# A change to a kernel

A Trainium2 kernel in Tile. Each change is traced through the code before it is run; then its result is given, and at the end why.

## The inputs

From the reference program:

~~~python
D_MODEL = 1024
BATCH = 1
SEQ = 512
DEPTH = 1
GRID_W = 64
CTX_LEN = 256
HEAD_DIM = 64
ATTN_HEADS = 8
ATTN_KV_HEADS = 2
GQA_GROUP = ATTN_HEADS // ATTN_KV_HEADS
RET_HEADS = 8
ATTN_WIDTH = ATTN_HEADS * HEAD_DIM
KV_WIDTH = ATTN_KV_HEADS * HEAD_DIM
RET_WIDTH = RET_HEADS * HEAD_DIM
MIX_WIDTH = ATTN_WIDTH + RET_WIDTH
IN_PROJ_WIDTH = ATTN_WIDTH + 2 * KV_WIDTH + 4 * RET_WIDTH
SPLITS = (ATTN_WIDTH, ATTN_WIDTH + KV_WIDTH, ATTN_WIDTH + 2 * KV_WIDTH,
          ATTN_WIDTH + 2 * KV_WIDTH + RET_WIDTH, ATTN_WIDTH + 2 * KV_WIDTH + 2 * RET_WIDTH,
          ATTN_WIDTH + 2 * KV_WIDTH + 3 * RET_WIDTH)
FFN_HIDDEN = -(-8 * D_MODEL // (3 * 256)) * 256
N_MOD = 6
QBLOCK = 128
RET_CHUNK = 128
ROPE_BASE = 10000.0
ATTN_SCALE = HEAD_DIM ** -0.5
EPS = 1e-6
N_MIXERS = 2
N_HY_LAYERS = (DEPTH + N_MIXERS - 1) // N_MIXERS
N_ML_LAYERS = DEPTH // N_MIXERS
SHORT_W = 3
HY_EMB_BANDS = 16
HY_EMB_DIM = 1 + 2 * HY_EMB_BANDS
HY_FILTER_WIDTH = 64
ML_HEADS = 4
def setup_inputs(seed=0):
    out = dict(first_inputs(seed))
    for name, value in second_inputs(seed + 1).items():
        if name != "x":
            out[name + "_2"] = value
    return out
def setup_inputs(seed=0):
    import zlib
    import numpy as np
    out = dict(_drawn_inputs(seed))
    spreads = {}
    factors = {'g_post_mix': 3.685,
     'g_pre_ffn': 2.929,
     'g_post_ffn': 3.753,
     'q_norm_g': 8.0,
     'k_norm_g': 8.0,
     'mod_b_2': 3.708,
     'norm_g_2': 8.0,
     'final_g_2': 19.845,
     'hy_b_in_2': 8.0,
     'hy_sc_b_2': 8.0,
     'hy_f_b1_2': 8.0,
     'hy_f_b2_2': 8.0,
     'hy_f_b3_2': 7.363,
     'hy_freq_2': 8.0,
     'hy_b_out_2': 200.0,
     'ffn_conv_b_2': 58.98}
    for name, (base, spread) in spreads.items():
        noise = np.random.default_rng([zlib.crc32(name.encode()), seed]).standard_normal(out[name].shape)
        drawn = base * np.exp(spread * noise) if base else spread * noise
        out[name] = jnp.asarray(drawn.astype(out[name].dtype))
    for name, factor in factors.items():
        out[name] = (out[name] * factor).astype(out[name].dtype)
    return out
~~~

## The kernel

This version passes the check below. Parts that the changes do not touch are left out, as marked.

~~~python
import math
from contextlib import ExitStack
import numpy as np
import concourse.bass as bass
from concourse import mybir
from concourse.masks import make_identity
F32 = mybir.dt.float32
F32R = mybir.dt.float32r
AF = mybir.ActivationFunctionType
ALU = mybir.AluOpType
AX = mybir.AxisListType
PSUM = bass.MemoryType.PSUM
DRAM = bass.MemoryType.DRAM
D = 1024
N = 512
NCTX = 256
KD = 8
FH = 2816
EPS = 1e-6
C1 = 6.28125
C2 = 2.0 * math.pi - C1
MAGIC = 12582912.0
PI_LO = 3.1415925
NT4 = 28
NFR = 5
FOFF = 0
FA = lambda i: 2 if i < 35 else 0
NEND = 6*17-12-70+2
NT2 = 12
PARTS1 = ((0, 6), (6, 11))
PARTS2 = ((0, 6), (6, 11))
def build(ctx, tc, d):
    nc = tc.nc
    V, A, G, PE = nc.vector, nc.scalar, nc.gpsimd, nc.tensor
    uid = [0]
    def nm(s):
        uid[0] += 1
        return f"{s}_{uid[0]}"
    const = ctx.enter_context(tc.tile_pool(name="const", bufs=1))
    tmp = ctx.enter_context(tc.tile_pool(name="tmp", bufs=2))
    dram = ctx.enter_context(tc.tile_pool(name="dram", bufs=1, space=DRAM))
    psp = ctx.enter_context(tc.tile_pool(name="psp", bufs=2, space=PSUM))
    def t4(shape, dt=F32):
        return tmp.tile(shape, dt, tag="t4", name=nm("t4"), bufs=NT4)
    def t2(shape, dt=F32):
        return tmp.tile(shape, dt, tag="t2", name=nm("t2"), bufs=NT2)
    def sm(shape, dt=F32):
        return tmp.tile(shape, dt, tag="sm", name=nm("sm"), bufs=12)
    def pa2():
        return psp.tile([128, 2, 512], F32, tag="pa", name=nm("pa"), bufs=2)
    def pb():
        return psp.tile([128, 512], F32, tag="pb", name=nm("pb"), bufs=3)
    def pg():
        return psp.tile([128, 512], F32, tag="pg", name=nm("pg"), bufs=1)
    def f(ap):
        return ap.bitcast(F32)
    def split(hi, lo, src):
        A.activation(hi, src, AF.Copy)
        V.tensor_tensor(lo, src, f(hi), op=ALU.subtract)
    def wload(view, shape, own=True):
        raw = tmp.tile(shape, F32, tag="raw", name=nm("raw"), bufs=4)
        nc.sync.dma_start(out=raw, in_=view)
        if own:
            hi = tmp.tile(shape, F32R, tag="hi", name=nm("hi"), bufs=4)
            lo = tmp.tile(shape, F32R, tag="lo", name=nm("lo"), bufs=4)
        else:
            hi, lo = t4(shape, F32R), t4(shape, F32R)
        split(hi, lo, raw)
        return hi, lo
    def mm3(ps, pairs, start=True, stop=True):
        ops = ([(a, c) for a, b, c, e in pairs] + [(a, e) for a, b, c, e in pairs]
               + [(b, c) for a, b, c, e in pairs])
        for i, (l, r) in enumerate(ops):
            PE.matmul(ps, l, r, start=start and i == 0, stop=stop and i == len(ops) - 1)
    def bcl(a, n):
        return a.rearrange("p (m o) -> p m o", o=1).to_broadcast([a.shape[0], a.shape[1], n])
    def hchunks(n):
        his, los = [], []
        for _ in range(n):
            a = t4([128, 2, 512], F32R)
            his.append(a[:, 0])
            los.append(a[:, 1])
        return his, los
    ident = const.tile([128, 128], F32, name="ident")
    make_identity(nc, ident)
    mhalf = const.tile([128, 8], F32, name="mhalf")
    G.memset(mhalf, -0.5)
    def rstd(out, ms):
        G.tensor_scalar(out, ms, 1.0, EPS, op0=ALU.mult, op1=ALU.add)
        G.tensor_tensor(out, out, mhalf[:, :out.shape[-1]], op=ALU.pow)
    tabs = {}
    def load_tabs(i0, i1):
        raws = {}
        for i in range(i0, i1):
            raws[i] = t2([128, 4, 128])
            nc.sync.dma_start(out=raws[i], in_=d["k_tab"][:, 4 * i:4 * i + 4])
        return raws
    def split_tabs(raws):
        for i, raw in raws.items():
            hl = t4([128, 2, 4, 128], F32R)
            split(hl[:, 0], hl[:, 1], raw)
            tabs[i] = hl
    def tb(i):
        return tabs[i // 4][:, 0, i % 4], tabs[i // 4][:, 1, i % 4]
    def load_tok(src, eng=None):
        t = t4([128, 1024])
        (eng or nc.sync).dma_start(out=t, in_=src)
        return t
    vrows = t2([128, 4, 128])
    nc.sync.dma_start(out=vrows, in_=d["p_rows"].rearrange("(b p) e -> p b e", p=128))
    cols = const.tile([128, 512], F32, name="cols")
# ... lines 112 to 115 left out
    def col(key, i=0, w=1):
        return cols[:, _ROWS[key] + i:_ROWS[key] + i + w]
# ... lines 118 to 120 left out
    sel12 = const.tile([12, 12, 32], F32, name="sel12")
    V.tensor_copy(sel12, ident[:12, :12].rearrange("p (a o) -> p a o", o=1).to_broadcast([12, 12, 32]))
    cm = const.tile([128, 2, 8, 32], F32, name="cm")
    V.memset(cm, 0.0)
    csl = const.tile([128, 24], F32, name="csl")
# ... lines 126 to 129 left out
    modc = const.tile([128, 2, 48], F32, name="modc")
    modcc = const.tile([128, 16], F32, name="modcc")
    msave = dram.tile([2, 12, 512], F32, name="msave")
    def fr(shape):
        return tmp.tile(shape, F32, tag="fr", name=nm("fr"), bufs=NFR)
    def mod_round(blk, r):
        w = d["w_mod"] if blk == 0 else d["mod_w_2"]
        ps = pg()
        for h in range(2):
            for k in range(8):
                o = 2048 * r + 1024 * h
                if blk + r > 0:
                    raws = [fr([128, 512]) for _ in range(2)]
                    for g in range(2):
                        nc.sync.dma_start(out=raws[g], in_=w[128 * k:128 * k + 128, o + 512 * g:o + 512 * g + 512])
                else:
                    n = 8 * h + k
                    raw = t4([128, 1024]) if n > 11 else tmp.tile([128, 1024], F32, tag=("raw", "hi", "lo")[n % 3],
                                                                  name=nm("raw"), bufs=4)
                    nc.sync.dma_start(out=raw, in_=w[128 * k:128 * k + 128, o:o + 1024])
                    raws = [raw[:, 0:512], raw[:, 512:1024]]
                for g in range(4):
                    PE.matmul(ps[32 * g:32 * g + 32, 256 * h:256 * h + 256], cm[:, blk, k],
                              raws[g // 2][:, 256 * (g % 2):256 * (g % 2) + 256], start=k == 0, stop=False,
                              tile_position=(0, 32 * g))
                if k == 7:
                    if h == 0:
                        br = fr([12, 512])
                        nc.sync.dma_start(out=br, in_=d["b_mod"] if blk == 0 else d["mod_b_2"])
                    for g in range(4):
                        PE.matmul(ps[32 * g:32 * g + 32, 256 * h:256 * h + 256], sel12[:, 4 * r + 2 * h + g // 2],
                                  br[:, 256 * (g % 2):256 * (g % 2) + 256], start=False, stop=True,
                                  tile_position=(0, 32 * g))
                if blk + r > 0 or n % 2 == 1:
                    yield
        ms = fr([128, 512])
        V.tensor_copy(ms, ps)
        pt = pg()
        for q in range(4):
            PE.transpose(pt[:, 128 * q:128 * q + 128], ms[:, 128 * q:128 * q + 128], ident)
        src = pt.rearrange("p (h q g e) -> p h g q e", h=2, q=2, g=4)
        def put(dst, j):
            for h in range(2):
                V.tensor_copy(dst[:, 8 * h:8 * h + 8].rearrange("p (g q) -> p g q", g=4), src[:, h, :, :, j])
        put(modc[:, blk, 16 * r:16 * r + 16], 0)
        if blk == 0 and r == 0:
            put(modcc, 1)
        if r > 0:
            for h in range(2):
                dst = msave[blk, 4 * r + 2 * h:4 * r + 2 * h + 2].rearrange("a (b e) -> (a b) e", b=2)
                nc.sync.dma_start(out=dst, in_=ms[0:128:32, 256 * h:256 * h + 256])
        yield
    def make_gate(blk, i, gpost):
        dst = t4([128, 1024])
        src = msave[blk, 2 * i:2 * i + 2].rearrange("a e -> (a e)")
        nc.sync.dma_start(out=dst, in_=src.partition_broadcast(128))
        if gpost is not None:
            G.tensor_tensor(dst, dst, gpost, op=ALU.mult)
        return dst
    scol = const.tile([128, 5, 8], F32, name="scol")
    def make_scale(i, sc, gk, g0=0):
        V.scalar_tensor_tensor(scol[:, i], sc, 1.0, col(gk, g0, 8), op0=ALU.add, op1=ALU.mult)
    wor = []
    def load_wor(ch2):
        t = t4([128, 2, 512])
        for h in range(2):
            src = d["hy_f_wout_2"].rearrange("k (w n) -> k w n", w=2)[:, :, 512 * ch2:512 * ch2 + 512]
            nc.sync.dma_start(out=t[64 * h:64 * h + 64], in_=src)
        wor.append(t)
# ... lines 199 to 201 left out
    negt = const.tile([128, 4], F32, name="negt")
# ... lines 203 to 207 left out
    for _ in range(6):
# ... lines 209 to 231 left out
        V.tensor_scalar(kq, kq, MAGIC, None, op0=ALU.subtract)
# ... lines 233 to 245 left out
    kspec = dram.tile([128, 4, 4, 2, 256], F32, name="kspec")
    ones = const.tile([128, 32], F32, name="ones")
    V.memset(ones, 1.0)
    FC = [0, 1, 2, 3]
    FCN = {2: 4, 3: 5}
    FS = [6, 7, 8, 9]
    FSN = {2: 10, 3: 11}
    def fwd_terms(part, name):
        base, neg = (FC, FCN) if part == 0 else (FS, FSN)
        r0 = 0 if name[0] == "P" else 1
        r1 = r0 + 2
        return [(base[r0], r0), (neg[r1] if name[1:] else base[r1], r1)]
    sinv = const.tile([128, 8], F32, name="sinv")
    f_ab, f_in = {}, {}
    def filter_in(q):
        wo = t4([128, 2, 2, 256], F32R)
        split(wo[:, 0], wo[:, 1], wor[q // 2][:, :, 256 * (q % 2):256 * (q % 2) + 256])
        win_ = t4([128, 4, 256])
        for r in range(4):
            A.activation(win_[:, r], delta[:, 256 * q:256 * q + 256], AF.Exp, scale=negt[:, r:r + 1])
        f_in[q] = wo, win_
# ... lines 267 to 300 left out
    def filter_dft(q):
        ab = f_ab.pop(q)
        kb = [t4([128, 2, 2, 256]) for _ in range(2)]
        def tr(ps, part, tpart, name):
            mm3(ps, [(tb(ti)[0], tb(ti)[1], ab[r][:, 0, part], ab[r][:, 1, part]) for ti, r in fwd_terms(tpart, name)])
        for i, (pn_, qn_) in enumerate((("P", "Q"), ("P'", "Q'"))):
# ... lines 307 to 314 left out
            else:
                A.activation(qs_[:, 0:256], ps[:, 1, 0:256], AF.Copy)
                A.activation(qs_[:, 256:512], ps[:, 1, 256:512], AF.Copy, scale=-1.0)
            for n, op in enumerate((ALU.add, ALU.subtract)):
                V.tensor_tensor(kb[n][:, i].rearrange("p a e -> p (a e)"), ps[:, 0], qs_, op=op)
        for n in range(2):
            nc.sync.dma_start(out=kspec[:, q, 2 * n:2 * n + 2], in_=kb[n])
    for _ in first:
        pass
    make_scale(0, modc[:, 0, 8:16], "g_pre_mix")
    make_scale(1, modcc[:, 8:16], "g_pre_mix")
    def fillers():
        yield from mod_round(0, 1)
        yield from mod_round(0, 2)
        make_scale(2, modc[:, 0, 32:40], "g_pre_ffn")
        for r in range(3):
            yield from mod_round(1, r)
        make_scale(3, modc[:, 1, 8:16], "norm_g", 0)
        make_scale(4, modc[:, 1, 32:40], "norm_g", 8)
        yield
    filler = fillers()
    def fill(n=1):
        with tc.high_priority(offset=-FOFF):
            for _ in range(n):
                next(filler, None)
    class NormT:
        def __init__(self, scale, bias, hi, lo):
            self.scale, self.bias, self.hi, self.lo, self.xh = scale, bias, hi, lo, {}
        def tile(self, t, src, keep=True):
            ss = sm([128, 2])
            xn = t4([128, 1024]) if keep else src
            junk = tmp.tile([128, 1024], F32, tag="junk", name=nm("junk"), bufs=1)
            A.activation(junk, src, AF.Square, scale=1.0 / 32, accum_out=ss[:, 0:1])
            rstd(ss[:, 1:2], ss[:, 0:1])
            V.tensor_scalar(xn, src, ss[:, 1:2], None, op0=ALU.mult)
            self.xh[t] = xn
# ... lines 351 to 368 left out
    for _ in range(4):
# ... lines 370 to 382 left out
    for t in range(2):
        ntc.tile(t, tok_in["ctx", t], keep=False)
    h_hi, h_lo = hchunks(8)
    nt = NormT(scol[:, 0], modc[:, 0, 0:8], h_hi, h_lo)
    for t in range(4):
        nt.tile(t, tok_in["x", t], keep=False)
# ... lines 389 to 393 left out
    pbc = const.tile([128, 144], F32, name="pbc")
    nc.sync.dma_start(out=pbc, in_=d["p_bcast"].partition_broadcast(128))
    qkg = pbc[:, 0:128].rearrange("p (a e) -> p a e", a=2)
    ropeg = t4([128, 2, 2, 4, 64])
    for s in range(2):
        for e in range(2):
            G.tensor_tensor(ropeg[:, s, e], rope[:, e],
                            qkg[:, s].rearrange("p (o e) -> p o e", o=1).to_broadcast([128, 4, 64]), op=ALU.mult)
    rpos = const.tile([128, 4], F32, name="rpos")
    nc.sync.dma_start(out=rpos, in_=d["k_rpos"])
    lg = const.tile([128, 2, 8], F32, name="lg")
    A.activation(lg, pbc[:, 128:144].rearrange("p (a e) -> p a e", a=2), AF.Exp)
    V.tensor_scalar(lg, lg, -1.0, None, op0=ALU.mult)
    qdec = const.tile([128, 8, 2], F32, name="qdec")
    kdec = const.tile([128, 8, 2], F32, name="kdec")
    for i in range(2):
        A.activation(qdec[:, :, i], lg[:, i], AF.Exp, scale=rpos[:, i:i + 1])
        A.activation(kdec[:, :, i], lg[:, i], AF.Exp, scale=rpos[:, 2 + i:3 + i])
    V.tensor_scalar(kdec, kdec, 0.125, None, op0=ALU.mult)
    cdec = const.tile([128, 8], F32, name="cdec")
    for i in range(2):
        s = slice(64 * i, 64 * i + 64)
        A.activation(cdec[s], lg[s, i], AF.Exp, scale=128.0)
    dm = t2([128, 4, 128])
    nc.sync.dma_start(out=dm, in_=d["k_dist"])
    mask = t4([128, 8, 128])
# ... lines 420 to 425 left out
    win = d["w_in"].rearrange("(k p) n -> p k n", p=128)
    def proj(c0, w, toks):
        out = {}
        big = [pa2(), pa2()]
        for t in toks:
            out[t] = pb() if t in ("c0", "c1") else big[t // 2][:, t % 2]
        ks = 1024 // w
        for k0 in range(0, 8, ks):
            wh, wl = wload(win[:, k0:k0 + ks, c0:c0 + w], [128, ks, w])
            for t in toks:
                xh, xl, u = (c_hi, c_lo, int(t[1])) if t in ("c0", "c1") else (h_hi, h_lo, t)
                s = slice(128 * u, 128 * u + 128)
                mm3(out[t][:, :w], [(xh[k0 + k][:, s], xl[k0 + k][:, s], wh[:, k], wl[:, k]) for k in range(ks)],
                    start=k0 == 0, stop=k0 + ks == 8)
        return out
    def stage(ps, w):
        st_ = [t4([128, 2, w]) for _ in range(2)]
        for t in ORD:
            A.activation(st_[t // 2][:, t % 2], ps[t][:, :w], AF.Copy)
        for t in range(4):
            ps[t] = st_[t // 2][:, t % 2]
    ORD = (0, 3, 1, 2)
    def rope_apply(out, src, cosb, sinb, nh):
        s3 = src.rearrange("p (h e) -> p h e", h=nh)
        bc = lambda a: a.rearrange("p (o e) -> p o e", o=1).to_broadcast([128, nh, 64])
        a = t2([128, nh, 64])
        b = t2([128, nh, 64])
        V.tensor_tensor(a, s3, bc(cosb), op=ALU.mult)
        V.tensor_tensor(b, s3, bc(sinb), op=ALU.mult)
        G.tensor_tensor(out[:, :, 0:32], a[:, :, 0:32], b[:, :, 32:64], op=ALU.subtract)
        G.tensor_tensor(out[:, :, 32:64], b[:, :, 0:32], a[:, :, 32:64], op=ALU.add)
    def T4(dst, src_of, eng=None):
        pt = pb()
        for c in range(4):
            PE.transpose(pt[:, 128 * c:128 * c + 128], src_of(c), ident)
        A.activation(dst, pt.rearrange("p (c e) -> p c e", c=4), AF.Copy)
    ALLT = ["c0", "c1", 0, 1, 2, 3]
# ... lines 463 to 468 left out
    kT = [t4([128, 4, 256]) for _ in range(2)]
# ... lines 470 to 473 left out
    kfb = {}
# ... lines 475 to 496 left out
    for ta, tb_, steps in (("c0", "c1", (0, 1)), (0, 3, (2,)), (1, 2, (3, 4))):
        for t in (ta, tb_):
            ps = pk[t]
            kfb[t] = t4([128, 8, 2, 64])
            if t in ("c0", "c1"):
                for i in range(2):
                    V.tensor_tensor(kfb[t][:, :, i], ps.rearrange("p (h e) -> p h e", h=8), bcl(kdec[:, :, i], 64), op=ALU.mult)
            else:
                kn = t2([128, 8, 64])
                rope_apply(kn, ps, rope[:, 0, t], rope[:, 1, t], 8)
                for i in range(2):
                    G.tensor_tensor(kfb[t][:, :, i], kn, bcl(kdec[:, :, i], 64), op=ALU.mult)
                T4(kT[t // 2][:, :, 128 * (t % 2):128 * (t % 2) + 128],
                   lambda c: kn[:, 2 * c:2 * c + 2].rearrange("p h e -> p (h e)"))
        for i, s in enumerate(steps):
            state_step(s, ta if i == 0 else tb_, tb_ if i == 0 else ta)
    pq = proj(768, 512, [0, 1, 2, 3])
    stage(pq, 512)
    qn, qT, qfT = {}, {}, {}
    for t in range(4):
        qn_ = t2([128, 8, 64])
        rope_apply(qn_, pq[t], rope[:, 0, t], rope[:, 1, t], 8)
        qT[t] = t2([128, 4, 128])
        T4(qT[t], lambda c: qn_[:, 2 * c:2 * c + 2].rearrange("p h e -> p (h e)"))
        qfb = t4([128, 8, 2, 64])
        for i in range(2):
            G.tensor_tensor(qfb[:, :, i], qn_, bcl(qdec[:, :, i], 64), op=ALU.mult)
        qfT[t] = t4([128, 8, 128])
        for hh in range(2):
            T4(qfT[t][:, 4 * hh:4 * hh + 4], lambda c: qfb[:, 4 * hh + c].rearrange("p i e -> p (i e)"))
    rhl = [t4([128, 2, 4, 128], F32R) for _ in range(4)]
    r_hi = [lambda t, c=c: rhl[t][:, 0, c] for c in range(4)]
    r_lo = [lambda t, c=c: rhl[t][:, 1, c] for c in range(4)]
    pg_ = proj(2304, 512, [0, 1, 2, 3])
    sgate = [t4([128, 2, 512]) for _ in range(2)]
    for t in range(4):
        A.activation(sgate[t // 2][:, t % 2], pg_[t], AF.Silu)
    ams, pos = {}, {}
    def r_score(t):
        am = t4([128, 8, 128])
        for hh in range(2):
            pt = pb()
            for c in range(4):
                p0 = 64 * hh
                PE.matmul(pt[:, 128 * c:128 * c + 128], kT[t // 2][p0:p0 + 64, c, 128 * (t % 2):128 * (t % 2) + 128],
                          qT[t][p0:p0 + 64, c], start=True, stop=True)
            V.tensor_tensor(am[:, hh:8:2], pt.rearrange("p (c e) -> p c e", c=4), mask[:, hh:8:2], op=ALU.mult)
        ams[t] = am
    def r_out(t):
        po = pb()
        for h in range(8):
            s = slice(64 * h, 64 * h + 64)
            PE.matmul(po[:, s], ams[t][:, h], vr[t // 2][:, t % 2, s], start=True, stop=False)
            PE.matmul(po[:, s], qfT[t][:, h], stn(t)[:, s], start=False, stop=True)
        o3 = po.rearrange("p (h e) -> p h e", h=8)
        mu = sm([128, 3, 8])
        V.tensor_reduce(mu[:, 0], o3, axis=AX.X, op=ALU.add)
        V.tensor_scalar(mu[:, 0], mu[:, 0], 1.0 / 64, None, op0=ALU.mult)
        oc = t2([128, 8, 64])
        V.tensor_tensor(oc, o3, bcl(mu[:, 0], 64), op=ALU.subtract)
        sq = t2([128, 8, 64])
        A.activation(sq, oc, AF.Square, scale=0.125)
        V.tensor_reduce(mu[:, 1], sq, axis=AX.X, op=ALU.add)
        rstd(mu[:, 2], mu[:, 1])
        sg = sgate[t // 2][:, t % 2]
        G.tensor_tensor(oc, oc, bcl(mu[:, 2], 64), op=ALU.mult)
        V.tensor_tensor(sg, sg, oc.rearrange("p h e -> p (h e)"), op=ALU.mult)
    def r_trans(t):
        sg = sgate[t // 2][:, t % 2]
        pt = pb()
        for c in range(4):
            PE.transpose(pt[:, 128 * c:128 * c + 128], sg[:, 128 * c:128 * c + 128], ident)
        hl = rhl[t]
        p3 = pt.rearrange("p (c e) -> p c e", c=4)
        A.activation(hl[:, 0], p3, AF.Copy)
        V.tensor_tensor(hl[:, 1], p3, f(hl[:, 0]), op=ALU.subtract)
# ... lines 573 to 575 left out
    kvs = t4([128, 4, 256])
    for t in range(4):
        A.activation(kvs[:, t], pkv[t][:, :256], AF.Copy)
    kvc = t2([128, 2, 256])
    for i in range(2):
        A.activation(kvc[:, i], pkv[ALLT[i]][:, :256], AF.Copy)
    def akv(src, t0, n):
        k4 = src[:, :, 0:128].rearrange("p t (h e) -> p t h e", h=2)
        ss = sm([128, 2, 8])
        sq = t2([128, 4, 128])[:, 0:n]
        A.activation(sq, src[:, :, 0:128], AF.Square, scale=0.125)
        V.tensor_reduce(ss[:, 0, 0:2 * n], sq.rearrange("p t (h e) -> p (t h) e", h=2), axis=AX.X, op=ALU.add)
        rstd(ss[:, 1, 0:2 * n], ss[:, 0, 0:2 * n])
        kn = t2([128, 4, 2, 64])[:, 0:n]
        rs = ss[:, 1, 0:2 * n]
        if t0 == 0:
            V.tensor_tensor(kn, k4, qkg[:, 1].rearrange("p (t h e) -> p t h e", t=1, h=1).to_broadcast([128, n, 2, 64]),
                            op=ALU.mult)
        else:
            bc = lambda e: ropeg[:, 1, e].rearrange("p t (h e) -> p t h e", h=1).to_broadcast([128, 4, 2, 64])
            a = t2([128, 4, 2, 64])
            b = t2([128, 4, 2, 64])
            V.tensor_tensor(a, k4, bc(0), op=ALU.mult)
            V.tensor_tensor(b, k4, bc(1), op=ALU.mult)
            G.tensor_tensor(kn[:, :, :, 0:32], a[:, :, :, 0:32], b[:, :, :, 32:64], op=ALU.subtract)
            G.tensor_tensor(kn[:, :, :, 32:64], b[:, :, :, 0:32], a[:, :, :, 32:64], op=ALU.add)
        kf = t2([128, 8, 64])[:, 0:2 * n]
        V.tensor_tensor(kf, kn.rearrange("p t h e -> p (t h) e"), bcl(rs, 64), op=ALU.mult)
        for t in range(n):
            kk = t2([128, 2, 2, 2, 64], F32R)
            kt = kf[:, 2 * t:2 * t + 2]
            A.activation(kk[:, :, 0], kt.rearrange("p h (o e) -> p h o e", o=1).to_broadcast([128, 2, 2, 64]), AF.Copy)
            V.tensor_tensor(kk[:, :, 1], kt.rearrange("p h (o e) -> p h o e", o=1).to_broadcast([128, 2, 2, 64]),
                            f(kk[:, :, 0]), op=ALU.subtract)
            pt = pb()
            for g in range(2):
                for l in range(2):
                    o = 256 * g + 128 * l
                    PE.transpose(pt[:, o:o + 128], f(kk[:, g, l]).rearrange("p i e -> p (i e)"), ident)
            u = t0 + t
            for g in range(2):
                A.activation(akT[g][u // 3][:, :, 128 * (u % 3):128 * (u % 3) + 128],
                             pt[:, 256 * g:256 * g + 256].rearrange("p (l e) -> p l e", l=2), AF.Copy)
            vps = src[:, t, 128:256].rearrange("p (h e) -> p h e", h=2)
            va = av[u // 3][:, u % 3]
            A.activation(va[:, :, 0:64], vps, AF.Copy)
            V.tensor_tensor(va[:, :, 64:128], vps, f(va[:, :, 0:64]), op=ALU.subtract)
    r_score(0)
    r_score(1)
    r_out(0)
    r_score(2)
    r_out(1)
    r_score(3)
    r_out(2)
    r_trans(0)
    r_out(3)
    r_trans(1)
    akv(kvc, 0, 2)
    r_trans(2)
    akv(kvs, 2, 4)
    r_trans(3)
    fill(12)
    aqT = [t4([128, 2, 512], F32R) for _ in range(4)]
    paq = proj(0, 512, [0, 1, 2, 3])
    stage(paq, 512)
    def aq(t):
        ps = paq[t]
        ss = sm([128, 2, 8])
        sq = t2([128, 512])
        A.activation(sq, ps, AF.Square, scale=0.125)
        V.tensor_reduce(ss[:, 0], sq.rearrange("p (h e) -> p h e", h=8), axis=AX.X, op=ALU.add)
        rstd(ss[:, 1], ss[:, 0])
        qn_ = t2([128, 8, 64])
        rope_apply(qn_, ps, ropeg[:, 0, 0, t], ropeg[:, 0, 1, t], 8)
        qf = t2([128, 8, 64])
        V.tensor_tensor(qf, qn_, bcl(ss[:, 1], 64), op=ALU.mult)
        qs = t4([128, 8, 128], F32R)
        A.activation(qs[:, :, 0:64], qf, AF.Copy)
        V.tensor_tensor(qs[:, :, 64:128], qf, f(qs[:, :, 0:64]), op=ALU.subtract)
        for hh in range(2):
            pt = pb()
            for c in range(4):
                PE.transpose(pt[:, 128 * c:128 * c + 128], f(qs[:, 4 * hh + c]), ident)
            for c2 in range(2):
                A.activation(aqT[2 * hh + c2][:, :, 128 * t:128 * t + 128],
                             pt[:, 256 * c2:256 * c2 + 256].rearrange("p (c e) -> p c e", c=2), AF.Copy)
    for t in range(4):
        aq(t)
    def rowvec(key):
        t = t4([128, 1024])
        nc.sync.dma_start(out=t, in_=d[key].partition_broadcast(128))
        return t
# ... lines 668 to 671 left out
    def a_score(h, qh, u):
        g, t = h // 4, 2 * qh + u
        s2 = pa2()
        for kh in range(2):
            for l in range(2):
                PE.matmul(s2[:, kh, 0:384], aqT[h // 2][:, h % 2, 128 * t:128 * t + 128], akT[g][kh][:, l],
                          start=l == 0, stop=l == 1)
        mx = sm([128, 4])
        V.tensor_reduce(mx[:, 0:1], s2[:, :, 0:384], axis=AX.XY, op=ALU.max)
        V.tensor_scalar(mx[:, 1:2], mx[:, 0:1], -0.125, None, op0=ALU.mult)
        pn = t4([128, 2, 384])
        A.activation(pn, s2[:, :, 0:384], AF.Exp, bias=mx[:, 1:2], scale=0.125, accum_out=mx[:, 2:3])
        V.reciprocal(mx[:, 3:4], mx[:, 2:3])
        G.tensor_scalar(pn, pn, mx[:, 3:4], 1.0, op0=ALU.mult, op1=ALU.mult)
        pns[h, qh, u] = pn
    def a_trans(h, qh, u):
        if u == 0:
            pTs[h, qh] = [[t4([128, 3, 256], F32R) for _ in range(2)] for _ in range(2)]
        pT = pTs[h, qh]
        pn = pns.pop((h, qh, u))
        for kh in range(2):
            pt = pb()
            for c in range(3):
                PE.transpose(pt[:, 128 * c:128 * c + 128], pn[:, kh, 128 * c:128 * c + 128], ident)
            p3 = pt[:, :384].rearrange("p (c e) -> p c e", c=3)
            o = slice(128 * u, 128 * u + 128)
            A.activation(pT[kh][0][:, :, o], p3, AF.Copy)
            V.tensor_tensor(pT[kh][1][:, :, o], p3, f(pT[kh][0][:, :, o]), op=ALU.subtract)
    def a_out(h, qh):
        pT = pTs.pop((h, qh))
        if h % 2 == 0 and qh == 0:
            att[h // 2] = t2([128, 512])
        po = pb()[:, 0:256]
        n = 0
        for i in range(2):
            for kc in range(6):
                PE.matmul(po, av[kc // 3][:, kc % 3, h // 4], pT[kc // 3][i][:, kc % 3], start=n == 0, stop=n == 11)
                n += 1
        lo = t2([64, 256])
        A.activation(lo, po[64:128], AF.Copy)
        V.tensor_tensor(att[h // 2][64 * (h % 2):64 * (h % 2) + 64, 256 * qh:256 * qh + 256], po[0:64], lo, op=ALU.add)
        if h % 2 == 1 and qh == 1:
            split(m_hi[h // 2], m_lo[h // 2], att.pop(h // 2))
    LAG = 2
    for i in range(len(steps) + LAG + 1):
        if i < len(steps):
            a_score(*steps[i])
        if 0 <= i - LAG < len(steps):
            a_trans(*steps[i - LAG])
        if i - LAG - 1 >= 0 and steps[i - LAG - 1][2] == 1:
            a_out(*steps[i - LAG - 1][:2])
        fill(FA(i))
    fill(NEND)
    def at(a, t):
        return a(t) if callable(a) else a[:, 128 * t:128 * t + 128]
    def out_mm(ps, w, hi, lo, k0, t, nk):
        mm3(ps, [(at(hi[k0 + k], t), at(lo[k0 + k], t), w[0][:, k], w[1][:, k]) for k in range(2)],
            start=k0 == 0, stop=k0 + 2 == nk)
    def out_load(view, k, hf):
        return wload(view[:, k:k + 2, 512 * hf:512 * hf + 512], [128, 2, 512])
    def out_part(view, hi, lo, nk, n0, finish):
        for hf in range(2):
            big = pa2()
            po = [big[:, 0], big[:, 1]]
            if hf == 0:
                big = pa2()
                po += [big[:, 0], big[:, 1]]
            else:
                po += [pb(), pb()]
            for k0 in range(0, nk, 2):
                w = out_load(view, n0 + k0, hf)
                for t in range(4):
                    out_mm(po[t], w, hi, lo, k0, t, nk)
                if k0 % 4 == 2:
                    fill(2)
            for t in range(4):
                finish(t, hf, po[t])
    def out_last(view, hi, lo, nk, n0, finish):
        po = [[pb(), pb()], [pb(), pg()]]
        for p in range(2):
            if p == 1:
                for t in range(2):
                    big = pa2()
                    po.append([big[:, 0], big[:, 1]])
            for k0 in range(0, nk, 2):
                ws = [out_load(view, n0 + k0, hf) for hf in range(2)]
                for t in (2 * p, 2 * p + 1):
                    for hf in range(2):
                        out_mm(po[t][hf], ws[hf], hi, lo, k0, t, nk)
                if p == 1 and k0 in (0, 2):
                    finish(k0 // 2, po[k0 // 2])
        for t in (2, 3):
            finish(t, po[t])
# ... lines 765 to 768 left out
    xsave = dram.tile([512, 1024], F32, name="xsave")
    def finish(t, po):
        ss = sm([128, 4])
        for h in range(2):
            junk = t2([128, 512])
            A.activation(junk, po[h], AF.Square, scale=1.0 / 32, accum_out=ss[:, h:h + 1])
        V.tensor_scalar(ss[:, 2:3], ss[:, 0:1], ss[:, 1:2], EPS, op0=ALU.add, op1=ALU.add)
        G.tensor_tensor(ss[:, 3:4], ss[:, 2:3], mhalf[:, 0:1], op=ALU.pow)
        for h in range(2):
            o = slice(512 * h, 512 * h + 512)
            g_ = t2([128, 512])
            V.scalar_tensor_tensor(g_, po[h], ss[:, 3:4], gate[:, o], op0=ALU.mult, op1=ALU.mult)
            V.tensor_tensor(xt[t][:, o], xt[t][:, o], g_, op=ALU.add)
        nc.sync.dma_start(out=xsave[128 * t:128 * t + 128], in_=xt[t])
        nt0.tile(t, xt[t])
        if t == 1:
            nt0.pair(1)
    out_last(d["w_out"].rearrange("(k p) n -> p k n", p=128), m_hi + r_hi, m_lo + r_lo, 8, 0, finish)
    def up_pair(view, c0, hi, lo, ps):
        for k0 in range(0, 8, 4):
            wh, wl = wload(view[:, k0:k0 + 4, c0:c0 + 256], [128, 4, 256])
            for i in range(2):
                s = slice(128 * i, 128 * i + 128)
                mm3(ps[i], [(wh[:, k, s], wl[:, k, s], hi[k0 + k], lo[k0 + k]) for k in range(4)],
                    start=k0 == 0, stop=k0 == 4)
            if k0 == 0:
                fill(2)
        return ps
    def up_first(view, cs, hi, lo, pss, mid):
        ws = [[wload(view[:, k0:k0 + 4, c0:c0 + 256], [128, 4, 256]) for k0 in (0, 4)] for c0 in cs]
        for th in range(2):
            o = slice(256 * th, 256 * th + 256)
            for w, ps in zip(ws, pss):
                for i in range(2):
                    s = slice(128 * i, 128 * i + 128)
                    mm3(ps[i][:, o], [(w[k // 4][0][:, k % 4, s], w[k // 4][1][:, k % 4, s], hi[k][:, o], lo[k][:, o])
                                      for k in range(8)])
            if th == 0:
                mid()
    def pairs_ps():
        big = pa2()
        return [big[:, 0], big[:, 1]], [pb(), pb()]
    def ffn(hi, lo, w_up, w_dn, act, part_done, start, finish, parts, mid):
        upv = w_up.rearrange("(k p) n -> p k n", p=128)
        dnv = w_dn.rearrange("(k p) n -> p k n", p=128)
        for part, (p0, p1) in enumerate(parts):
            nch = 2 * (p1 - p0)
            hh, hl = [], []
            for jp in range(p0, p1):
                a_, b_ = hchunks(2)
                hh += a_
                hl += b_
                cs = (FH + 256 * jp, 256 * jp)
                pss = pairs_ps()
                if jp == 0:
                    up_first(upv, cs, hi, lo, pss, mid)
                else:
                    for c0, ps in zip(cs, pss):
                        up_pair(upv, c0, hi, lo, ps)
                if jp == 0:
                    fill(4)
                for i in range(2):
                    j = 2 * jp + i
                    act(j, pss[1][i], pss[0][i], hh[j - 2 * p0], hl[j - 2 * p0])
            if part == len(parts) - 1:
                fill(99)
                start()
                out_last(dnv, hh, hl, nch, 2 * p0, finish)
            else:
                out_part(dnv, hh, hl, nch, 2 * p0, part_done)
    def act1(j, ap, bp, oh, ol):
        s = t2([128, 512])
        A.activation(s, ap, AF.Silu)
        V.tensor_tensor(s, s, bp, op=ALU.mult)
        split(oh, ol, s)
    y, un = {}, {}
    u_hi, u_lo = [], []
    nt1 = NormT(scol[:, 3], modc[:, 1, 0:8], u_hi, u_lo)
    def part1(t, hf, ps):
        if hf == 0:
            y[t] = t4([128, 1024])
        A.activation(y[t][:, 512 * hf:512 * hf + 512], ps, AF.Copy)
    def start1():
        un["gate"] = make_gate(0, 5, rowvec("g_post_ffn"))
        un["x"] = [load_tok(xsave[128 * t:128 * t + 128]) for t in range(4)]
    def finish1(t, po):
        ss = sm([128, 2])
# ... lines 856 to 858 left out
        junk = tmp.tile([128, 1024], F32, tag="junk", name=nm("junk"), bufs=1)
        A.activation(junk, y[t], AF.Square, scale=1.0 / 32, accum_out=ss[:, 0:1])
# ... lines 861 to 864 left out
        nt1.tile(t, y[t])
# ... lines 866 to 873 left out
    cbias = const.tile([128, 24], F32, name="cbias")
    V.tensor_tensor(cbias, col("sc_w", 24, 24), col("hy_b_in", 0, 24), op=ALU.mult)
    V.tensor_tensor(cbias, cbias, col("sc_b", 0, 24), op=ALU.add)
    def hy_conv(ps, cidx, out):
        pr = t2([128, 512])
        A.activation(pr, ps, AF.Identity, bias=col("hy_b_in", cidx))
        A.activation(out, ps, AF.Identity, bias=cbias[:, cidx:cidx + 1], scale=col("sc_w", 24 + cidx))
        V.scalar_tensor_tensor(out[:, 1:512], pr[:, 0:511], col("sc_w", cidx), out[:, 1:512], op0=ALU.mult, op1=ALU.add)
        V.scalar_tensor_tensor(out[:, 0:511], pr[:, 1:512], col("sc_w", 48 + cidx), out[:, 0:511], op0=ALU.mult, op1=ALU.add)
    z = {}
    def hy_z(cp):
        cs = (1024 + 256 * cp, 2048 + 256 * cp)
        pss = pairs_ps()
        if cp == 0:
            up_first(hin, cs, u_hi, u_lo, pss, lambda: nt1.pair(3))
        else:
            for c0, ps in zip(cs, pss):
                up_pair(hin, c0, u_hi, u_lo, ps)
        z[cp] = t4([128, 2, 512])
        for i in range(2):
            c = 2 * cp + i
            a_ = t2([128, 512])
            hy_conv(pss[0][i], 8 + c, a_)
            b_ = t2([128, 512])
            hy_conv(pss[1][i], 16 + c, b_)
            V.tensor_tensor(z[cp][:, i], a_, b_, op=ALU.mult)
    o_hi, o_lo = [], []
    def hy_x0(cp):
        big = pa2()
        p0 = up_pair(hin, 256 * cp, u_hi, u_lo, [big[:, 0], big[:, 1]])
        h, l = hchunks(2)
        for i in range(2):
            c = 2 * cp + i
            a_ = t2([128, 512])
            hy_conv(p0[i], c, a_)
            V.tensor_tensor(a_, a_, z[cp][:, i], op=ALU.mult)
            split(h[i], l[i], a_)
        o_hi.extend(h)
        o_lo.extend(l)
    IC0, IC1, IC2, IC2N, IC3, IS0N, IS1N, IS2, IS2N, IS3, IS3N, IC1N = range(12, 24)
    def hy_long(cb):
# ... lines 915 to 927 left out
        def trz(ps, name):
            for pt_ in range(2):
                mm3(ps[:, 256 * pt_:256 * pt_ + 256],
                    [(tb(ti)[0], tb(ti)[1], zT[0][:, r], zT[1][:, r]) for ti, r in fwd_terms(pt_, name)])
        Z = [t4([128, 2, 512]) for _ in range(2)]
# ... lines 933 to 949 left out
        Y = [t4([128, 2, 2, 256]) for _ in range(2)]
# ... lines 951 to 960 left out
        E = []
# ... lines 962 to 975 left out
        for r in (0, 2, 1, 3):
            ps = pb()[:, 0:256]
            mm3(ps, [(tb(ti)[0], tb(ti)[1], src[:, 0, a_], src[:, 1, a_]) for ti, src, a_ in terms[r]])
            A.activation(yn[r // 2][:, r % 2], ps, AF.Copy)
        for c2 in range(2):
            c = 2 * cb + c2
            pt = pb()
            for r in range(4):
                PE.transpose(pt[:, 128 * r:128 * r + 128], yn[r // 2][:, r % 2, 128 * c2:128 * c2 + 128], ident)
            zb = t2([128, 512])
            G.tensor_scalar(zb, zc[:, c2], col("hy_bias", c), 0.0, op0=ALU.mult, op1=ALU.add)
            V.scalar_tensor_tensor(zc[:, c2].rearrange("p (m r) -> p r m", r=4), pt.rearrange("p (r m) -> p r m", r=4),
                                   sinv[:, c:c + 1], zb.rearrange("p (m r) -> p r m", r=4), op0=ALU.mult, op1=ALU.add)
    hy_z(0)
    hy_z(1)
    hy_long(0)
    hy_z(2)
    hy_long(1)
    hy_z(3)
    hy_long(2)
    hy_x0(0)
    hy_long(3)
    for cp in range(1, 4):
        hy_x0(cp)
    gate1 = make_gate(1, 2, None)
    bo = rowvec("hy_b_out_2")
    G.tensor_tensor(bo, bo, gate1, op=ALU.mult)
# ... lines 1003 to 1005 left out
        G.tensor_tensor(xt[t], xt[t], bo, op=ALU.add)
    f_hi, f_lo = hchunks(8)
    nt2 = NormT(scol[:, 4], modc[:, 1, 24:32], f_hi, f_lo)
    def finish_h(t, po):
        for h in range(2):
            o = slice(512 * h, 512 * h + 512)
            g_ = t2([128, 512])
            V.tensor_tensor(g_, po[h], gate1[:, o], op=ALU.mult)
            V.tensor_tensor(xt[t][:, o], xt[t][:, o], g_, op=ALU.add)
        nt2.tile(t, xt[t])
        if t == 1:
            nt2.pair(1)
    out_last(d["hy_w_out_2"].rearrange("(k p) n -> p k n", p=128), o_hi, o_lo, 8, 0, finish_h)
    def cw(tap, j):
        i = 22 * tap + j
        return col("conv_w", i) if i < 99 else col("conv_w2", i - 99)
    def act2(j, ap, gp, oh, ol):
        acc = t2([128, 512])
        A.activation(acc, gp, AF.Identity, bias=col("conv_b", j), scale=cw(4, j))
# ... lines 1025 to 1036 left out
        V.tensor_tensor(acc, acc, ap, op=ALU.mult)
# ... lines 1038 to 1040 left out
    def part2(t, hf, ps):
        o = slice(512 * hf, 512 * hf + 512)
        g_ = t2([128, 512])
        V.tensor_tensor(g_, ps, gate2[:, o], op=ALU.mult)
        G.tensor_tensor(xt[t][:, o], xt[t][:, o], g_, op=ALU.add)
    def finish2(t, po):
        for h in range(2):
            o = slice(512 * h, 512 * h + 512)
            g_ = t2([128, 512])
            V.tensor_tensor(g_, po[h], gate2[:, o], op=ALU.mult)
            V.tensor_tensor(xt[t][:, o], xt[t][:, o], g_, op=ALU.add)
        ss = sm([128, 2])
        junk = t4([128, 1024])
        A.activation(junk, xt[t], AF.Square, scale=1.0 / 32, accum_out=ss[:, 0:1])
        rstd(ss[:, 1:2], ss[:, 0:1])
        V.scalar_tensor_tensor(junk, xt[t], ss[:, 1:2], fg, op0=ALU.mult, op1=ALU.mult)
        nc.sync.dma_start(out=d["out"][128 * t:128 * t + 128], in_=junk)
    ffn(f_hi, f_lo, d["ffn_w_up_2"], d["ffn_w_down_2"], act2, part2, lambda: None, finish2, PARTS2, lambda: nt2.pair(3))
def _constants():
# ... lines 1060 to 1069 left out
    pos = np.concatenate([t[:, None], np.cos(bw), -np.sin(bw)], -1).astype(f4)
# ... lines 1071 to 1076 left out
    C, S = [], []
# ... lines 1078 to 1093 left out
_ROWS = {
# ... lines 1095 to 1097 left out
_SHAPES = {
# ... lines 1099 to 1130 left out
def kernel(**inputs):
# ... lines 1132 to 1136 left out
    for name, a in arrays.items():
        d[name[3:]] = nc.dram_tensor(name, a.shape, mybir.dt.from_np(a.dtype), kind="ExternalInput").ap()
    d["out"] = nc.dram_tensor("out_0", (N, D), F32, kind="ExternalOutput").ap()
# ... lines 1140 to 1144 left out
~~~

## The check

Each version is built for the chip and then run in the instruction-level simulator with its race detector on. The run must end, and the outputs must be finite and agree with the reference within bounds. A version can fail by a data race, a semaphore race, a deadlock, NaN or inf, wrong values, a read of memory that it has not written, or a refusal by the build. The simulator fills memory that was never written with NaN and refuses most reads of bytes that still belong to an earlier tile. Tile gives a tile its slot at its first write; tiles of one tag take their slots in the order in which the code first writes them, while other ready work may be reordered; a deadlock over slots is found when the kernel is built.

## Change 1, to the kernel above

~~~diff
--- before.py
+++ after.py
@@ -24,8 +24,8 @@
 NT4 = 28
 NFR = 5
 FOFF = 0
-FA = lambda i: 2 if i < 35 else 0
-NEND = 6*17-12-70+2
+NF1 = 52 - 12
+FH_ = 4
 NT2 = 12
 PARTS1 = ((0, 6), (6, 11))
 PARTS2 = ((0, 6), (6, 11))
@@ -85,6 +85,8 @@
     make_identity(nc, ident)
     mhalf = const.tile([128, 8], F32, name="mhalf")
     G.memset(mhalf, -0.5)
+    mone = const.tile([128, 1], F32, name="mone")
+    G.memset(mone, -1.0)
     def rstd(out, ms):
         G.tensor_scalar(out, ms, 1.0, EPS, op0=ALU.mult, op1=ALU.add)
         G.tensor_tensor(out, out, mhalf[:, :out.shape[-1]], op=ALU.pow)
@@ -327,9 +329,11 @@
         yield from mod_round(0, 1)
         yield from mod_round(0, 2)
         make_scale(2, modc[:, 0, 32:40], "g_pre_ffn")
-        for r in range(3):
+        yield from mod_round(1, 0)
+        make_scale(3, modc[:, 1, 8:16], "norm_g", 0)
+        yield
+        for r in range(1, 3):
             yield from mod_round(1, r)
-        make_scale(3, modc[:, 1, 8:16], "norm_g", 0)
         make_scale(4, modc[:, 1, 32:40], "norm_g", 8)
         yield
     filler = fillers()
@@ -399,6 +403,8 @@
         for e in range(2):
             G.tensor_tensor(ropeg[:, s, e], rope[:, e],
                             qkg[:, s].rearrange("p (o e) -> p o e", o=1).to_broadcast([128, 4, 64]), op=ALU.mult)
+            if s == 0:
+                G.tensor_scalar(ropeg[:, s, e], ropeg[:, s, e], 0.125, 0.0, op0=ALU.mult, op1=ALU.add)
     rpos = const.tile([128, 4], F32, name="rpos")
     nc.sync.dma_start(out=rpos, in_=d["k_rpos"])
     lg = const.tile([128, 2, 8], F32, name="lg")
@@ -534,13 +540,14 @@
     ams, pos = {}, {}
     def r_score(t):
         am = t4([128, 8, 128])
+        pts = [pb(), pb()]
+        for c in range(4):
+            for hh in range(2):
+                p0 = 64 * hh
+                PE.matmul(pts[hh][:, 128 * c:128 * c + 128], kT[t // 2][p0:p0 + 64, c, 128 * (t % 2):128 * (t % 2) + 128],
+                          qT[t][p0:p0 + 64, c], start=True, stop=True, tile_position=(p0, 0))
         for hh in range(2):
-            pt = pb()
-            for c in range(4):
-                p0 = 64 * hh
-                PE.matmul(pt[:, 128 * c:128 * c + 128], kT[t // 2][p0:p0 + 64, c, 128 * (t % 2):128 * (t % 2) + 128],
-                          qT[t][p0:p0 + 64, c], start=True, stop=True)
-            V.tensor_tensor(am[:, hh:8:2], pt.rearrange("p (c e) -> p c e", c=4), mask[:, hh:8:2], op=ALU.mult)
+            V.tensor_tensor(am[:, hh:8:2], pts[hh].rearrange("p (c e) -> p c e", c=4), mask[:, hh:8:2], op=ALU.mult)
         ams[t] = am
     def r_out(t):
         po = pb()
@@ -677,11 +684,10 @@
                 PE.matmul(s2[:, kh, 0:384], aqT[h // 2][:, h % 2, 128 * t:128 * t + 128], akT[g][kh][:, l],
                           start=l == 0, stop=l == 1)
         mx = sm([128, 4])
-        V.tensor_reduce(mx[:, 0:1], s2[:, :, 0:384], axis=AX.XY, op=ALU.max)
-        V.tensor_scalar(mx[:, 1:2], mx[:, 0:1], -0.125, None, op0=ALU.mult)
+        V.tensor_reduce(mx[:, 1:2], s2[:, :, 0:384], axis=AX.XY, op=ALU.max, negate=True)
         pn = t4([128, 2, 384])
-        A.activation(pn, s2[:, :, 0:384], AF.Exp, bias=mx[:, 1:2], scale=0.125, accum_out=mx[:, 2:3])
-        V.reciprocal(mx[:, 3:4], mx[:, 2:3])
+        A.activation(pn, s2[:, :, 0:384], AF.Exp, bias=mx[:, 1:2], accum_out=mx[:, 2:3])
+        G.tensor_tensor(mx[:, 3:4], mx[:, 2:3], mone, op=ALU.pow)
         G.tensor_scalar(pn, pn, mx[:, 3:4], 1.0, op0=ALU.mult, op1=ALU.mult)
         pns[h, qh, u] = pn
     def a_trans(h, qh, u):
@@ -712,7 +718,7 @@
         V.tensor_tensor(att[h // 2][64 * (h % 2):64 * (h % 2) + 64, 256 * qh:256 * qh + 256], po[0:64], lo, op=ALU.add)
         if h % 2 == 1 and qh == 1:
             split(m_hi[h // 2], m_lo[h // 2], att.pop(h // 2))
-    LAG = 2
+    LAG = 1
     for i in range(len(steps) + LAG + 1):
         if i < len(steps):
             a_score(*steps[i])
@@ -720,8 +726,7 @@
             a_trans(*steps[i - LAG])
         if i - LAG - 1 >= 0 and steps[i - LAG - 1][2] == 1:
             a_out(*steps[i - LAG - 1][:2])
-        fill(FA(i))
-    fill(NEND)
+        fill(NF1 * (i + 1) // 35 - NF1 * i // 35)
     def at(a, t):
         return a(t) if callable(a) else a[:, 128 * t:128 * t + 128]
     def out_mm(ps, w, hi, lo, k0, t, nk):
@@ -742,8 +747,6 @@
                 w = out_load(view, n0 + k0, hf)
                 for t in range(4):
                     out_mm(po[t], w, hi, lo, k0, t, nk)
-                if k0 % 4 == 2:
-                    fill(2)
             for t in range(4):
                 finish(t, hf, po[t])
     def out_last(view, hi, lo, nk, n0, finish):
@@ -791,8 +794,6 @@
                 s = slice(128 * i, 128 * i + 128)
                 mm3(ps[i], [(wh[:, k, s], wl[:, k, s], hi[k0 + k], lo[k0 + k]) for k in range(4)],
                     start=k0 == 0, stop=k0 == 4)
-            if k0 == 0:
-                fill(2)
         return ps
     def up_first(view, cs, hi, lo, pss, mid):
         ws = [[wload(view[:, k0:k0 + 4, c0:c0 + 256], [128, 4, 256]) for k0 in (0, 4)] for c0 in cs]
@@ -825,13 +826,10 @@
                 else:
                     for c0, ps in zip(cs, pss):
                         up_pair(upv, c0, hi, lo, ps)
-                if jp == 0:
-                    fill(4)
                 for i in range(2):
                     j = 2 * jp + i
                     act(j, pss[1][i], pss[0][i], hh[j - 2 * p0], hl[j - 2 * p0])
             if part == len(parts) - 1:
-                fill(99)
                 start()
                 out_last(dnv, hh, hl, nch, 2 * p0, finish)
             else:
@@ -986,17 +984,12 @@
             G.tensor_scalar(zb, zc[:, c2], col("hy_bias", c), 0.0, op0=ALU.mult, op1=ALU.add)
             V.scalar_tensor_tensor(zc[:, c2].rearrange("p (m r) -> p r m", r=4), pt.rearrange("p (r m) -> p r m", r=4),
                                    sinv[:, c:c + 1], zb.rearrange("p (m r) -> p r m", r=4), op0=ALU.mult, op1=ALU.add)
-    hy_z(0)
-    hy_z(1)
-    hy_long(0)
-    hy_z(2)
-    hy_long(1)
-    hy_z(3)
-    hy_long(2)
-    hy_x0(0)
-    hy_long(3)
-    for cp in range(1, 4):
-        hy_x0(cp)
+    order = [(hy_z, 0), (hy_z, 1), (hy_long, 0), (hy_z, 2), (hy_long, 1), (hy_z, 3), (hy_long, 2), (hy_x0, 0), (hy_long, 3),
+             (hy_x0, 1), (hy_x0, 2), (hy_x0, 3)]
+    for fn, i in order:
+        fn(i)
+        fill(FH_)
+    fill(99)
     gate1 = make_gate(1, 2, None)
     bo = rowvec("hy_b_out_2")
     G.tensor_tensor(bo, bo, gate1, op=ALU.mult)
~~~

### Trace

1. The diff in its order.
- Constants: `FA` and `NEND` go; `NF1 = 40` and `FH_ = 4` come.
- `mone` [128,1], const pool, memset by GpSimd.
- `fillers()`: `make_scale(3, ...)` moves to just after `mod_round(1, 0)`, with its own `yield`.
- `ropeg[:, 0, e]` is multiplied by 0.125 in place on GpSimd.
- `r_score`: two `pb` tiles live together, c/hh loops exchanged, `tile_position=(p0, 0)`.
- `a_score`: negated max into `mx[:, 1:2]`, Exp without scale, reciprocal replaced by a GpSimd pow with `mone`.
- `LAG` 2 to 1; the loop's fill becomes `NF1 * (i + 1) // 35 - NF1 * i // 35`; `fill(NEND)` goes.
- Fills removed from `out_part`, `up_pair` and `ffn`, including `fill(99)`.
- The hyena calls become a list with `fill(4)` after each, then `fill(99)`.

2. Attention scale. The q rope tables hold 0.125 times their old values, so `qf` and `aqT` carry 0.125 and `s2` holds scaled scores. `rope_apply` is linear. The k tables (s = 1) are untouched. Exp of `s2 - max` equals the old `0.125*s - 0.125*max`. The table is finished before `aq` reads it, as a tracked dependence. The values agree.

3. `mx`. Column 1 is written by the reduce with `negate=True`, column 2 by `accum_out`, column 3 by the pow. Column 0 is neither written nor read. The pow is on SBUF operands [128,1], legal for GpSimd, and `mone` is written before. The sum is at least 1, so its inverse is finite.

4. `r_score`. Could two row tiles meet in one PSUM bank? The Trainium skill's PSUM page says that TensorE writes from different row tiles into one bank collide, and that queue order does not stop it. Here row 0 writes only `pts[0]` and row 64 only `pts[1]`, each a separate 2 KiB bank. The slice c = 0..3 in each bank is a lone start/stop matmul, so a cleared bit spoils no sum. Both tiles fit in the three `pb` slots, and a slot's next user waits for its VectorE read. Row positions match operand start partitions 0 and 64. Closed.

5. `LAG = 1`. Iteration i scores i, transposes i-1 and outputs i-2 if its u is 1. For i = 2: a_score(2), a_trans(1), and a_out only if step 0 had u = 1, which it does not; at i = 3 step 1 is output after both its transposes. At most two `pn` tiles overlap before release, fewer than before. No slot trouble arises.

6. The filler's length. For blk + r > 0 `mod_round` yields 2*8 times in the k loop and once at its end: 17. Yields 1-17 are (0,1), 18-34 are (0,2). The 35th `next` runs `make_scale(2)` and enters (1,0), whose yields are 35-51. The transposes and `put(modc[:, 1, 0:16])` run on the 51st `next`; `make_scale(3)` runs on the 52nd. So 52 advances are needed before block 1's norm is used, which matches `NF1 = 52 - 12`.

7. How many advances are made? `fill(12)` gives 12. The list `steps` is in omitted lines, but `a_out` must serve 8 heads and 2 halves with u = 0, 1: 32 entries, which agrees with the old 32 + 2 + 1 = 35 trips and `i < 35`. Now the loop has 32 + 1 + 1 = 34 trips, i = 0..33. The fill counts telescope: first trip 40//35 - 0 = 1; second 80//35 - 1 = 1; last, i = 33, ends at 40*34//35 = 1360//35 = 38. The sum is 38, not 40. Total 50. The old `NEND = 22` added to 12 and 70 gives 104, which is at least the old length 86, so the old code finished the filler there; it no longer does.

8. Is another fill met before the reader? Those in `out_part`, `up_pair` and `ffn` are removed, and `fill(99)` before `start()` too. The next printed one is `fill(FH_)` after `hy_z(0)`. Omitted lines (`state_step`, `finish1`, the setup loops) may hold calls, which cannot be seen; both the 52 - 12 budget and the old formula count only the 12.

9. Who reads? `nt1 = NormT(scol[:, 3], modc[:, 1, 0:8], ...)`. Inside `hy_z(0)`, `up_first(..., lambda: nt1.pair(3))` calls `pair`, whose body is left out, but the class keeps scale and bias for it alone, as `tile` uses neither. At that point 50 advances have been made: the 16th yield of (1,0) has passed, its copy out of PSUM and the `put` have not. Neither `scol[:, 3]` nor `modc[:, 1, 0:8]` has been written. Dependences follow the order of the code, so the later writes wait behind the reads rather than supplying them.

10. Does the half-done round lock the `pg` slot first? `ps` of (1,0) holds the single `pg` slot, and `out_last` takes `pg()` before the code's `V.tensor_copy(ms, ps)`. That copy depends only on `ps` and a free `fr` slot, whose earlier users are finished matmuls, so it is ready work that may be scheduled while `out_last` waits. The later `pt = pg()` comes behind both `out_last` tiles in tag order, and none of those needs `pt`. No cycle closes from the printed lines.

11. Other filler readers. `make_gate(0, 2)`-type reads and `scol[:, 2]` need advances up to 35; 50 suffice. After `hy_z(0)` the 12 calls of `fill(4)` offer 48 for the remaining 37 of 87, so `scol[:, 4]` and block 1's gates are ready in time.

12. Weighing. The arithmetic and PSUM changes close. The certain fault is the two missing advances: block 1's first norm takes a scale and bias never written. These are const-pool bytes with no earlier tile, so the simulator's fill of NaN is what is read, and it should spread through `u_hi`/`u_lo` into every hyena product. A slot deadlock is less likely, and only an unseen fill would rescue the run. The forecast is NaN.

Verdict before the run: it produces NaN or inf (chance of passing: 10 in 100).

### Result

The version read memory that it had not written, or went out of bounds.

~~~text
RuntimeError: Attempt to read data for sbuf tensor modc_96 (id: 15) accessed memory that's uninitialized
~~~

## Trying a fix

Steps 7 and 9 found it: `modc_96` is the tile `modc`, whose block 1 columns 0:8 `nt1.pair(3)` reads after 50 advances. The repair must supply 52: divide `NF1` by the loop's own trip count, because the divisor 35 outlived `LAG = 2`.

~~~diff
--- before.py
+++ after.py
@@ -727,5 +727,5 @@
         if i - LAG - 1 >= 0 and steps[i - LAG - 1][2] == 1:
             a_out(*steps[i - LAG - 1][:2])
-        fill(NF1 * (i + 1) // 35 - NF1 * i // 35)
+        fill(NF1 * (i + 1) // (len(steps) + LAG + 1) - NF1 * i // (len(steps) + LAG + 1))
     def at(a, t):
         return a(t) if callable(a) else a[:, 128 * t:128 * t + 128]
~~~

The counts now telescope to exactly 40 whatever the number of steps, so with `fill(12)` the 52nd advance runs `make_scale(3, ...)` before `hy_z(0)`, and no half-done round stands open there. The 35 remaining advances fit in 48. The main risk is a second fault: a `pg` or `t4` slot order within the hyena part. Printed lines show none. Chance of passing: 86 in 100.

The patched version passed the check.

The pass confirms that the two missing advances were the fault. The patch cures it: the total is 52 for any length of `steps`, and `LAG = 1` and the spread fills stay, so nothing is given up; it was not run on a chip. "`nt1.pair(3)` reads" guesses at left-out lines: the body of `pair` is hidden, and `finish1` may call `nt1.pair(1)` earlier, as `finish` does for `nt0`.

## Why change 1 failed

The rule comes from the message: simulated instructions may not take as bias or scale SBUF bytes nobody wrote. Tile orders a read and a write as the code places them, so a write that the generator emits later waits behind the read and cannot supply it. Before the change, `fill(NEND)` after the loop ran the generator to its end with 18 advances to spare, so one trip fewer would have done no harm, and `fill(99)` stood before `start()` as well.

By the code, a chip would take stale bytes as bias and scale: wrong values (not run).

The trace in hindsight. The fault was found, but the predicted form was not. Steps 6, 7 and 9 decided it, and their numbers hold on a recount, as do 104 against 86 and 37 of 87.

False: step 12, "the simulator's fill of NaN is what is read", and with it the forecast of NaN. The simulator refuses the read of `modc` itself, so nothing spreads as NaN.

The failing run settles step 8's doubt about unseen fills, since none wrote `modc` in time, and step 10's about a slot deadlock, since the kernel was built and simulated. The patched version's pass bears out steps 2 to 5 and step 11 as far as the check reaches. Step 7 infers the 32 entries of the left-out list `steps`, on which the patched version does not rely; step 9's reader rests on the left-out body of `pair`.

To carry over. When a generator's advances are spread over a loop by a fixed divisor, recount the trips after any change that alters their number, such as one to the loop's lag, and compare the total with the advance that writes the first value read, above all where catch-up calls were removed.
